# A change to a kernel

A Trainium2 kernel in raw Bass. Each change is traced through the code before it is run; then its result is given, and at the end why.

## The inputs

From the reference program:

~~~python
D_MODEL = 1024
BATCH = 1
SEQ = 1024
DEPTH = 1
CHUNK = 64
D_MIX = D_MODEL
D_MLSTM = D_MIX // 2
D_POOL = D_MIX - D_MLSTM
N_MLSTM_HEADS = 4
HEAD_DIM = D_MLSTM // N_MLSTM_HEADS
POOL_WINDOWS = (2, 4, 8, 16)
N_POOL_GROUPS = len(POOL_WINDOWS)
POOL_GROUP_DIM = D_POOL // N_POOL_GROUPS
CONV_WIDTH = 4
D_FF = 4 * D_MODEL
OFF_Q = 0
OFF_K = OFF_Q + D_MLSTM
OFF_V = OFF_K + D_MLSTM
OFF_G = OFF_V + D_MLSTM
OFF_O = OFF_G + 2 * N_MLSTM_HEADS
OFF_P = OFF_O + D_MLSTM
D_IN = OFF_P + D_POOL
ALPHA = (2.0 * DEPTH) ** 0.25
BETA = (8.0 * DEPTH) ** -0.25
LN_EPS = 1e-5
_first_inputs = first_inputs
_narrow_inputs = first_inputs
N_META = 16
Q_BLOCK = 128
D_CONV = 512
CONV_WIDTH_2 = 31
N_HEADS = 8
QK_NOPE = 64
QK_ROPE = 32
V_HEAD = 64
D_ATTN = N_HEADS * V_HEAD
Q_LORA = 384
KV_LORA = 256
ROPE_THETA = 10000.0
D_MIX_2 = D_CONV + D_ATTN
D_IN_2 = 2 * D_CONV + Q_LORA + KV_LORA + QK_ROPE
D_FF_2 = 2816
FFN_CONV_WIDTH = 3
EPS = 1e-6
NEG = -1e30
D_MIX_3 = 2 * D_MODEL
def setup_inputs(seed=0):
    out = dict(first_inputs(seed))
    for name, value in second_inputs(seed + 1).items():
        if name != "x":
            out[name + "_2"] = value
    for name, value in third_inputs(seed + 2).items():
        if name != "x":
            out[name + "_3"] = value
    return out
def setup_inputs(seed=0):
    import zlib
    import numpy as np
    out = dict(_drawn_inputs(seed))
    spreads = {}
    factors = {}
    for name, (base, spread) in spreads.items():
        noise = np.random.default_rng([zlib.crc32(name.encode()), seed]).standard_normal(out[name].shape)
        drawn = base * np.exp(spread * noise) if base else spread * noise
        out[name] = __import__('jax').numpy.asarray(drawn.astype(out[name].dtype))
    for name, factor in factors.items():
        out[name] = (out[name] * factor).astype(out[name].dtype)
    return out
~~~

## The kernel

This version passes the check below. Parts that the changes do not touch are left out, as marked.

~~~python
from contextlib import ExitStack
import numpy as np
import concourse.bass as bass
from concourse import mybir
P = 128
S = 1024
D = 1024
DC = D // P
META = 16
WIDE = 1044
PITCH = 1152
F32, F32R = mybir.dt.float32, mybir.dt.float32r
ACT, ALU, AX = mybir.ActivationFunctionType, mybir.AluOpType, mybir.AxisListType
ALPHA = 2.0 ** 0.25
LN_EPS, EPS = 1e-5, 1e-6
# ... lines 16 to 49 left out
        self.key, self.first, self.width, self.cols = key, first, width, cols
        self.slot, self.freed, self.done, self.tiles = slot, (slot, freed), None, 0
class Lane:
# ... lines 53 to 58 left out
    def settle(self):
        if self.tail is not None:
            self.wait_ge(*self.tail)
# ... lines 62 to 70 left out
    def tt(self, out, a, b, op, inc=None):
        self.mark(self.e.tensor_tensor(out, a, b, op), inc)
    def ts(self, out, a, s1, s2, op0, op1, inc=None):
# ... lines 74 to 77 left out
    def stt(self, out, a, s, b, op0, op1, inc=None):
        self.mark(self.e.scalar_tensor_tensor(out, a, s, b, op0, op1), inc)
    def scan(self, out, a, b, first, op0, op1, inc=None):
        self.mark(self.e.tensor_tensor_scan(out, a, b, first, op0, op1), inc)
    def reduce(self, out, a, op, inc=None, negate=False):
        self.mark(self.e.tensor_reduce(out, a, AX.X, op, negate=negate), inc)
    def reciprocal(self, out, a, inc=None):
        self.mark(self.e.reciprocal(out, a), inc)
    def dcopy(self, out, a, inc=None):
        self.mark(self.e.tensor_copy(out, a), inc)
    def memset(self, out, value, inc=None):
        self.mark(self.e.memset(out, value), inc)
    def act(self, out, a, func, bias=0.0, scale=1.0, accum=None, inc=None):
        if accum is None:
            self.mark(self.e.activation(out, a, func, bias=bias, scale=scale), inc)
        else:
            self.mark(self.e.activation(out, a, func, bias=bias, scale=scale, accum_out=accum), inc)
    def copy(self, out, a, inc=None):
        self.mark(self.e.copy(out, a), inc)
    def mm(self, products, inc, transpose=False):
# ... lines 98 to 121 left out
class Core:
    def __init__(self, nc, ctx, dram):
# ... lines 124 to 146 left out
        self.tiny = sb("tiny", [P, 4])
        self.ps = ctx.enter_context(nc.psum_tensor("psum", [P, 8, 512], F32))
# ... lines 149 to 167 left out
    def real(self, m):
        return self.res[:, m, META:META + S]
    def claim(self, key, width, cols, parts=1):
        before = []
# ... lines 172 to 184 left out
    def product(self, t, key, chunks, hi, lo, pieces, ready, parts=1, claimed=None):
        p, before = claimed or self.claim(key, len(pieces), pieces[0][1], parts)
# ... lines 187 to 190 left out
        for i, (t0, m) in enumerate(pieces):
# ... lines 192 to 216 left out
        before = []
# ... lines 218 to 235 left out
        before = [(self.slots[at], self.slot_uses[at])]
# ... lines 237 to 256 left out
    def product_by_piece(self, t, key, chunks, hi, lo, pieces, ready, parts, bank):
        block0 = len(self.blocks)
        self.blocks += chunks
        for i, (t0, m) in enumerate(pieces):
# ... lines 261 to 273 left out
    def moving_product(self, t, key, chunks, hi, lo, starts, ready):
# ... lines 275 to 279 left out
        for n, t0 in enumerate(starts):
# ... lines 281 to 299 left out
    def cast(self, a, tiles_done):
        while self.cast_next < min(tiles_done + 3, N_TILES):
            n = self.cast_next
            a.wait_ge(self.w_landed[n % 3], 16 * (n // 3 + 1))
            if n >= 3:
                a.wait_ge(*self.tile_used[n - 3])
            a.copy(self.w_hi[n % 3][:, :, :], self.w_raw[n % 3][:, :, :], inc=self.w_rounded)
            self.cast_next += 1
    def pool(self, g):
        for n in range(N_TILES):
            g.wait_ge(self.w_landed[n % 3], 16 * (n // 3 + 1))
            g.wait_ge(self.w_rounded, n + 1)
            for i in range(4):
                b = slice(BLOCKS // 4 * i, BLOCKS // 4 * (i + 1))
                g.tt(self.w_lo[n % 3][:, b, :], self.w_raw[n % 3][:, b, :], self.w_hi[n % 3][:, b, :].bitcast(F32),
                     ALU.subtract, inc=self.w_ready)
    def load(self, d, tiles_done):
        while self.load_next < min(tiles_done + 6, N_TILES):
            n = self.load_next
            if n >= 3:
                d.wait_ge(self.w_ready, 4 * (n - 2))
# ... lines 321 to 329 stand in the diff
        v.stt(scratch, sums, n * eps, scratch, ALU.add, ALU.mult, inc=sums_taken)
        v.settle()
        v.ts(scratch, scratch, -0.5 / n, 1.5, ALU.mult, ALU.add)
        v.settle()
        v.tt(out, out, scratch, ALU.mult, inc=inc)
        v.settle()
    def ones_of(self, view, pieces, banks):
        return [(self.ps[:, b, 0:m], self.ones[:, :], view[:, t0:t0 + m], True, True) for b, (t0, m) in zip(banks, pieces)]
class HalfNorm:
    ADDED = {0: 5, 1: 5, 4: 7, 5: 5}
    def sums(self, u):
        return sum(8 - self.ADDED.get(w, 0) for w in range(u))
    def adds(self, u):
        return sum(self.ADDED.get(w, 0) for w in range(u))
    def __init__(self, core):
        self.k = core
        s = core.s
        self.total, self.summed, self.mean = s("norm_total"), s("norm_summed"), s("norm_mean")
        self.centred, self.square, self.squares_summed = s("norm_centred"), s("norm_square"), s("norm_squares_summed")
        self.guess, self.scaled = s("norm_guess"), s("norm_scaled")
        self.added = s("norm_square_added")
# ... lines 351 to 358 left out
    def act_mean(self, a, u, mean):
        a.wait_ge(self.summed, u + 1)
        a.act(mean, self.k.ps[:, 4 + u % 2, :], ACT.Copy, scale=1.0 / D, inc=self.mean)
# ... lines 362 to 367 left out
    def act_square_of(self, a, u, k, x, total, squares):
        a.wait_ge(self.centred, 8 * u + k + 1)
        a.wait_ge(self.squares_summed, self.sums(u))
# ... lines 371 to 376 left out
    def act_square(self, a, u, k, x, squares):
        n = len(squares)
        a.wait_ge(self.centred, 8 * u + k + 1)
        a.wait_ge(self.squares_summed, self.sums(u) + max(k - n + 1, 0))
# ... lines 381 to 383 left out
        v.tt(x, x, mean, ALU.subtract, inc=self.centred)
    def act_guess(self, a, u, root, eps):
        a.wait_ge(self.squares_summed, self.sums(u + 1))
        self.k.root_guess(a, root, self.k.ps[:, 6 + u % 2, :], D, eps, self.guess)
    def dve_root(self, v, u, root, tmp, eps):
        v.wait_ge(self.guess, u + 1)
        self.k.root_newton(v, root, tmp, self.k.ps[:, 6 + u % 2, :], D, eps)
    def dve_scale(self, v, u, k, x, gain, root):
        v.stt(x, x, self.k.column(gain, k), root, ALU.mult, ALU.mult, inc=self.scaled)
# ... lines 393 to 395 left out
        v.ts(x, x, self.k.column(shift, k), None, ALU.add, None, inc=self.scaled)
class Mixer1:
# ... lines 398 to 452 left out
    def pe_first(self, t):
        k, products = self.k, []
        for key, cols in ((("gates",), [(0, OFF_G, 4), (32, OFF_G + 4, 4)]), (("q", 0), 0)):
# ... lines 456 to 461 left out
        for c in range(8):
            t.wait_ge(self.x_ready, c + 1)
            for p, tile in products:
                t.wait_ge(k.w_ready, 4 * tile + c // 2 + 1)
                w = k.w_hi[tile % 3][:, c, :], k.w_lo[tile % 3][:, c, :]
                for i, (t0, m) in enumerate(TWO):
# ... lines 468 to 489 left out
    def pe_attend(self, t, h, fill):
        k, ps = self.k, self.k.ps
        advance(fill, self.FILL[0])
        for r, row in enumerate((self.row_m, self.row_am)):
# ... lines 494 to 519 left out
        for i, (half, j, t0, w) in enumerate(self.BLOCKS_OF):
# ... lines 521 to 546 left out
        k, ps = self.k, self.k.ps
# ... lines 548 to 597 left out
    def act_prepare(self, a, h):
# ... lines 599 to 601 left out
        for i, dst in enumerate((self.q_t, self.k_t)):
# ... lines 603 to 608 left out
    def act_attend(self, a, h):
        k, ps = self.k, self.k.ps
# ... lines 611 to 614 left out
        for g in range(2):
            a.wait_ge(self.mixed, h)
            a.wait_ge(self.spread, 4 * h + 2 + g + 1)
            a.act(self.floor[:, g * 512:(g + 1) * 512], ps[:, 4 + g, :], ACT.Exp, scale=-1.0, inc=self.spread_out)
        def exp(i):
            pr = self.prob[:, (i % 2) * 512:(i % 2) * 512 + self.BLOCKS_OF[i][3]]
            a.wait_ge(self.shifted, 12 * h + i + 1)
            a.act(pr, pr, ACT.Exp, scale=-1.0, inc=self.exped)
        exp(0)
        for i, (half, *_) in enumerate(self.BLOCKS_OF):
# ... lines 625 to 634 left out
        sums = ps[:, 6:8, :]
        a.wait_ge(self.h_sum, h + 1)
        a.act(halves_of(self.floor[:, 0:S]), sums, ACT.Copy, scale=1.0 / P, inc=self.h_mean)
# ... lines 638 to 641 left out
        k.root_guess(a, halves_of(self.m_bc[:, 0:S]), sums, P, LN_EPS, self.h_guess)
        self.act_products(a, ("root", h))
    def act(self, a):
        k = self.k
        self.act_at = [0]
        k.cast(a, -2)
        for c in range(8):
            a.wait_ge(self.x_landed[c], 16)
            a.copy(k.x_hi[:, c, 0:S], k.res[:, c, 0:S], inc=self.x_rounded)
            if c == 0:
                k.cast(a, -1)
        k.cast(a, 0)
        e_row = self.work[0:4, 1, 0:S]
        self.act_products(a, "gates")
        a.wait_ge(self.size_f, 1)
        a.act(e_row, e_row, ACT.Exp, scale=-1.0)
        a.settle()
        a.wait_ge(k.ones_set, 1)
        a.act(e_row, e_row, ACT.Ln, bias=k.tiny[0:4, 2:3], inc=self.softplus)
        self.act_products(a, ("head", 0))
        self.act_prepare(a, 0)
        for h in range(H1):
            self.act_attend(a, h)
            self.act_products(a, ("head", h + 1))
            if h + 1 < H1:
                self.act_prepare(a, h + 1)
        a.wait_ge(*k.products["pool", self.POOLS[-1]].done)
        for i, c in enumerate(self.ORDER):
            if c < 4:
                a.wait_ge(self.mixed, c + 1)
                a.copy(k.x_hi[:, c, 0:S], self.mix[:, c, 0:S], inc=self.m_rounded)
            else:
                g, n = c - 4, self.POOLS.index(c - 4)
                a.wait_ge(self.pool_mm, n + 1)
                a.act(halves_of(k.x_hi[:, c, 0:S]), k.ps[:, 4 + 2 * (n % 2):6 + 2 * (n % 2), :], ACT.Copy,
                      scale=k.column("pool_scale", g), inc=self.m_rounded)
# ... lines 678 to 727 left out
    def dve_attend(self, v, h):
        k, ps = self.k, self.k.ps
# ... lines 730 to 739 left out
        for i, (half, j, t0, w) in enumerate(self.BLOCKS_OF):
# ... lines 741 to 770 left out
        k.root_newton(v, halves_of(self.m_bc[:, 0:S]), halves_of(self.prob[:, 0:S]), ps[:, 6:8, :], P, LN_EPS)
# ... lines 772 to 776 left out
    def dve(self, v):
        k, ps, work = self.k, self.k.ps, self.work
        self.dve_at = [0]
        v.memset(k.tiny[:, 0:1], LN_EPS)
        v.memset(k.tiny[:, 1:2], EPS)
        v.memset(k.tiny[:, 2:3], 1.0)
# ... lines 783 to 807 left out
        v.tt(B, i_row, A, ALU.subtract, inc=self.rows)
        v.settle()
        v.scan(M, one_row, B, 0.0, ALU.mult, ALU.max, inc=self.rows)
        v.settle()
        v.tt(AM, A, M, ALU.add, inc=self.rows)
# ... lines 813 to 821 left out
        for i, c in enumerate(self.ORDER):
# ... lines 823 to 831 left out
class Ffn1:
# ... lines 833 to 835 left out
    def __init__(self, core, mixer, norm):
        self.k, self.mixer, self.norm, s = core, mixer, norm, core.s
# ... lines 838 to 847 left out
        halves = lambda part, slot: [plain[:, part, slot, 512 * i:512 * i + 512] for i in range(2)]
        self.mean, self.root, self.root_tmp, *self.squares = halves(1, 4) + halves(1, 5) + halves(0, 4)
        self.root2b = self.total[:, 0:512]
        self.mean2, self.root2, *self.part2 = [self.tmp[:, i, 512 * j:512 * j + 512] for i in range(2) for j in range(2)]
        *self.squares2, self.root_tmp2 = [core.x_plain[:, 1, c, META + 512:META + S] for c in range(4)]
# ... lines 853 to 856 left out
        self.event = {e: i for i, e in enumerate(self.events)}
# ... lines 858 to 861 left out
        self.x2_squares = [self.part2[0], self.part2[1]] + [self.total2[:, META + 512 * i:META + 512 * i + 512] for i in range(2)]
    def sp(self, d):
# ... lines 864 to 866 left out
        for i in range(4):
            d.dma(k.res[:, 2 * i:2 * i + 2, META:META + S], dram["x"][2 * i:2 * i + 2].rearrange("k p t -> p k t"), self.x_again[i])
        k.load(d, k.at["norm 2"][0])
        d.wait_ge(*k.products["ff1", FF1 - 1, None].done)
        d.dma(k.res[:, :, 0:META], dram["meta"], self.meta)
        for i in range(2):
# ... lines 873 to 875 left out
            c0, c1 = (0, META + 512) if i == 0 else (META + 512, WIDE)
# ... lines 877 to 879 left out
    def pe_out_first(self, t):
# ... lines 881 to 889 left out
        for n, c in enumerate(self.ORDER):
# ... lines 891 to 934 left out
    def pe_project_four(self, t):
        k, ks, products = self.k, self.rows_of(7), []
        order = [(m, c) for m in range(2) for c in range(5)] + [(0, 5), (1, 5)] + [(m, c) for m in range(2, 4) for c in range(6)]
        block0, before = len(k.blocks), k.uses(0, 1)
# ... lines 939 to 942 left out
        for n, (m, c) in enumerate(order):
# ... lines 944 to 971 left out
    def pe(self, t):
# ... lines 973 to 991 left out
        halves = k.uses(0, 1, 2, 3)
        first_use = {0: halves[0:2], 1: halves[2:4]}
# ... lines 994 to 1010 left out
        t.mm([(k.ps[:, 7, 0:META], k.ones[:, :], self.part2[0][:, META * c:META * c + META], c == 0, c == 7) for c in range(8)],
# ... lines 1012 to 1059 left out
    def act_norm(self, a, u, squares, mean, root, name, eps, apply):
        i, cols = u % 2, slice(512 * (u % 2), 512 * (u % 2) + 512)
# ... lines 1062 to 1072 left out
        self.norm.act_guess(a, u, root, eps)
# ... lines 1074 to 1077 left out
    def act(self, a):
        k = self.k
        self.act_at = [len(k.finished[:k.at["mixed"][1]])]
        def apply_1(c, cols, x):
            a.act(x, x, ACT.Identity, bias=k.column("ln1_b", c))
# ... lines 1083 to 1086 left out
        for i in range(2):
            self.act_norm(a, i, self.squares, self.mean, self.root, "1", LN_EPS, apply_1)
# ... lines 1089 to 1095 left out
        for c in range(8):
            a.act(k.x_hi[:, c, 0:META], k.res[:, c, 0:META], ACT.Copy, scale=k.column("mix_norm_g_2", c), inc=self.edge_rounded)
        a.act(self.part2[0][:, 0:8 * META].rearrange("p (k t) -> p k t", k=8), k.res[:, :, 0:META], ACT.Square, inc=self.edge_square)
        self.act_products(a, "project 7")
        a.wait_ge(self.edge_summed, 1)
        a.copy(self.total2[:, 0:META], k.ps[:, 7, 0:META])
        def apply_2(half, c):
# ... lines 1103 to 1105 left out
            if half == 0:
                a.act(x, x, ACT.Identity, bias=k.column("ln2_b", c))
                a.settle()
            a.act(k.x_hi[:, c, META + cols.start:META + cols.stop], x, ACT.Copy, scale=k.column("mix_norm_g_2", c), inc=self.x2_rounded)
# ... lines 1110 to 1117 left out
        self.norm.act_guess(a, 2, self.root2, LN_EPS)
# ... lines 1119 to 1125 left out
        self.norm.act_guess(a, 3, self.root2b, LN_EPS)
# ... lines 1127 to 1168 left out
    def dve_norm(self, v, u, mean, root, tmp, name, gain, eps, split):
        i, cols = u % 2, slice(512 * (u % 2), 512 * (u % 2) + 512)
# ... lines 1171 to 1181 left out
        self.norm.dve_root(v, u, root, tmp, eps)
# ... lines 1183 to 1188 left out
    def dve(self, v):
# ... lines 1190 to 1195 left out
        for i in range(2):
            self.dve_norm(v, i, self.mean, self.root, self.root_tmp, "1", "ln1_g", LN_EPS, split_1)
# ... lines 1198 to 1203 left out
        v.memset(k.res[:, :, META + S:WIDE], 0.0)
        for x in (k.x_hi, k.x_lo):
            v.memset(x[:, :, META + S:WIDE].bitcast(F32), 0.0)
        for c in range(8):
            v.wait_ge(self.edge_rounded, c + 1)
            v.stt(k.x_lo[:, c, 0:META], k.res[:, c, 0:META], k.column("mix_norm_g_2", c), k.x_hi[:, c, 0:META].bitcast(F32),
# ... lines 1210 to 1217 left out
        def split_2(half, c):
            real = slice(META + 512 * half, META + 512 * half + 512)
# ... lines 1220 to 1229 left out
        self.norm.dve_root(v, 2, self.root2, self.root_tmp2, LN_EPS)
# ... lines 1231 to 1241 left out
        self.norm.dve_root(v, 3, self.root2b, self.root_tmp2, LN_EPS)
# ... lines 1243 to 1251 left out
CHUNKS2 = [(h, p, b) for h in range(H2) for p, (_, _, tiles) in enumerate(PIECES2) for b in range(tiles[-1] + 1)]
A_HEAD = len(CHUNKS2) // H2
class Mixer2:
# ... lines 1255 to 1260 left out
    def __init__(self, core, ffn):
# ... lines 1262 to 1273 left out
        self.rms, self.comp_total, self.sig = T[8], T[9], T[10]
# ... lines 1275 to 1286 left out
        self.rope_landed, self.rms_sum, self.rms_guess = s("rope_landed"), s("rms_sum"), s("rms_guess")
# ... lines 1288 to 1300 left out
    def sp(self, d):
        k, dram = self.k, self.k.dram
        d.wait_ge(self.ffn.h0_spilled, 32)
        d.wait_ge(self.rms_guess, 1)
# ... lines 1305 to 1316 left out
    def pe_branch(self, t):
# ... lines 1318 to 1320 left out
        for n, summed in enumerate((1, 8, 13)):
# ... lines 1322 to 1330 left out
    def act_sums(self, a, n, out, scale):
        for r, (t0, m) in zip(self.u_ring[n], THREE):
            a.wait_ge(self.filled, r + 1)
            a.act(out[:, t0:t0 + m], self.k.ps[:, 3 + r % 3, 0:m], ACT.Copy, scale=scale, inc=self.copied)
    def act_branch(self, a):
# ... lines 1336 to 1340 left out
        for c, (ready, freed) in enumerate(((2, 0), (3, 0), (5, 4), (7, 6))):
# ... lines 1342 to 1344 left out
        for n in range(2):
# ... lines 1346 to 1357 left out
            for c in range(4):
                a.act(M[c], M[c], ACT.Silu, scale=k.column("conv_ln_g_2", c), bias=k.column("conv_ln_b_2", c), inc=self.u_step_a)
# ... lines 1360 to 1423 left out
        p, before = k.claim(key, 3, 348)
# ... lines 1425 to 1428 left out
    def pe_idle(self, t, n):
        for _ in range(n):
            t.e.matmul(self.k.ps[:, 6, 0:P], self.k.ones[:, :], self.k.ident[:, :], start=True, stop=True, skip_group_check=True)
# ... lines 1432 to 1476 left out
    def pe_values(self, t):
        k = self.k
        yield from k.moving_product(t, "v2", [("w_ukv_2", c * P, P, [(0, 2 * j * P + 64, 64), (64, (2 * j + 1) * P + 64, 64)])
                                              for c in range(2) for j in range(4)],
                                    [k.x_hi[:, 3 + c, :] for c in range(2)], [k.x_lo[:, 3 + c, :] for c in range(2)],
                                    [0] + [META + n * P for n in range(8)], lambda c: (self.p_ready, c + 1))
# ... lines 1483 to 1503 left out
    def first_key(self, i):
        return META + (i - 1) * P if i else 0
    def first_col(self, i):
        return META if i in (4, 8) else 0
    def scores(self, i):
        b, nk = (0 if i > 4 else 2), META + i * P - self.first_col(i)
# ... lines 1510 to 1512 left out
    def pe_score(self, t, h, i):
# ... lines 1514 to 1525 left out
        nk = META + i * P - k0
        edges = sorted({0, nk} | {e for e in (512,) if e < nk})
        products = [(out[:, c:e], q[0:QK, q0:q0 + P], keys[0:QK, k0 + c:k0 + e], True, True) for c, e in zip(edges, edges[1:])]
        if i == 1:
            small = self.small_scores()
            products += [(small[:, 16 * x:16 * x + 16], q[0:QK, self.first_key(j):self.first_key(j) + P], keys[0:QK, 0:META], True, True)
                         for x, j in enumerate(self.SMALL)]
        t.mm(products, self.scored)
    def pe_row(self, t, h, p):
# ... lines 1535 to 1538 left out
        for i in PIECES2[p][2]:
            w = P if i else META
# ... lines 1541 to 1544 left out
    def chunk(self, c):
# ... lines 1546 to 1548 left out
        return slice(0, P if b else META), q0, t0 + m - q0
# ... lines 1550 to 1579 left out
        r, bank = self.pe_ring(t, (self.inverted, u + 1))
        self.sums_ring.append(r)
        t.wait_ge(self.o_copied, u + 1)
        raw = self.o_raw[u % 2]
        t.mm([(self.k.ps[0:w, bank, x:x + 1], raw[64:65, x * P:x * P + w], self.k.ident[64:65, 64:65], True, True)
              for x, w in self.columns(u)], self.filled, transpose=True)
    def pe_spread(self, t, u):
        r, bank = self.pe_ring(t, (self.o_out, u + 1))
        self.spread_ring.append(r)
        t.wait_ge(self.inverted, u + 1)
        t.mm([(self.k.ps[0:64, bank, x * P:x * P + w], self.inverse[0:w, u % 2, x:x + 1].broadcast_to([w, 64]), self.k.ident[0:w, 0:w], True, True)
              for x, w in self.columns(u)], self.filled, transpose=True)
    def pe(self, t):
        k = self.k
        self.ring_freed, self.copies, self.items, self.u_ring = [], 0, 0, []
        self.rows, self.chunk_ring, self.sums_ring, self.spread_ring = {}, [], [], []
        branch = self.pe_branch(t)
        self.pe_first(t)
        k.label(("a", 0))
        self.pe_gate(t, 1)
        for i in (3, 4):
# ... lines 1601 to 1607 stand in the diff
        self.pe_ones(t, ("q rms",), self.comp_total, self.row_total, 3, self.rms_sum)
        for c in (2, 3):
            self.pe_gate(t, c)
        advance(branch, self.early_taps())
        k.label("latents")
        self.pe_idle(t, 12)
        drain(self.pe_values(t))
        drain(self.pe_keys(t, 0))
        drain(self.pe_queries(t, 0))
        k.label("heads")
        self.pe_idle(t, 12)
        for i in self.SCORE_AT.values():
            self.pe_score(t, 0, i)
        for p in range(3):
            self.pe_row(t, 0, p)
        self.pe_chunk(t, 0)
        self.pe_chunk(t, 1)
        for c in range(len(CHUNKS2)):
            h, s = divmod(c, A_HEAD)
            if s == 0:
                fill = self.pe_next_head(t, h + 1) if h + 1 < H2 else iter(())
# ... lines 1629 to 1649 left out
            t.wait_ge(*freed)
        for n, first in (("uo", 0), ("oo", 4)):
            for m in range(8):
                drain(k.product(t, (n, m), [block_of("w_out_2", first + c, m * P) for c in range(4)],
                                lambda c: k.hi_rows[:, first + c, :], lambda c: k.lo_rows[:, first + c, :], SPACED,
                                lambda c, i: [(self.m_ready, first + c + 1)]))
            if n == "uo":
                self.pe_ones(t, ("o rms",), self.A[3], self.o_total, 3, self.rms_sum)
        k.label("out 2")
    def act_root(self, a, key, out, nth, n):
        p = self.k.products[key]
        a.wait_ge(self.rms_sum, nth - 1)
        self.k.root_guess(a, thirds_of(out), self.k.view(p), n, EPS, self.rms_guess)
    def rms_parts(self):
        return [(lambda x: halves_of(x[:, META:META + S]), self.k.ps[:, 6:8, :]), (lambda x: x[:, 0:META], self.total[:, 0:META])]
    def act_gate(self, a, c):
        p = self.k.products["gate", c]
        self.k.cast(a, p.tiles)
        if c == 0:
            for name, out in (("gate", self.sig), ("a", self.u_pad[:, 0, CONV2 - 1:])):
                p = self.k.products[name, 0]
# ... lines 1671 to 1680 stand in the diff
        a.act(self.sig, self.sig, ACT.Sigmoid, inc=self.gate_sig)
        self.k.cast(a, self.k.products["a", c].tiles)
    def act_squares(self, a, rows):
        k = self.k
        for n, i in enumerate(rows):
            p = k.products["c", i]
            k.cast(a, p.tiles)
            a.wait_ge(*p.freed)
            a.wait_ge(*k.products["a", 1].freed)
            if n > 1:
                a.wait_ge(self.row_total, 2)
            a.act(self.sig if n else self.comp_total, self.T[i], ACT.Square, inc=self.row_square)
    def act_products(self, a, name):
        k = self.k
        for p in k.since(self.act_at, name):
            kind, n, i = p.key if len(p.key) == 3 else (*p.key, None)
            k.cast(a, p.tiles)
            a.wait_ge(*p.done)
            cols = None if i is None else slice(THREE[i][0], THREE[i][0] + THREE[i][1])
            bank = k.ps[:, p.first, :]
            if kind == "v2":
                rows = slice(0, P if n else META)
                a.wait_ge(self.p_ready, 2)
                a.copy(self.v_t[rows, n, :, 0:64], bank[rows, :].rearrange("p (h c) -> p h c", h=H2), inc=p)
            elif kind == "keys":
# ... lines 1706 to 1708 left out
                for x in range(2):
                    rows = bank[64 * x:64 * x + 64, 0:p.cols]
                    a.act(self.keys[(2 * n + x) % 3][0:64, cols], rows, ACT.Copy, scale=QK ** -0.5)
                    a.act(self.keys_r[x][0:64, cols], rows, ACT.Copy, scale=QK ** -0.5, inc=p if x else None)
# ... lines 1713 to 1719 left out
    def act_round(self, a, h):
# ... lines 1721 to 1723 left out
        a.copy(self.q_r[0:QK, 0:META + S], self.q_t[h % 2][0:QK, 0:META + S], inc=self.q_rounded)
# ... lines 1725 to 1728 left out
    def act_exp(self, a, c):
# ... lines 1730 to 1733 left out
        if self.diagonal(c) is None:
            a.act(probs[rows, 0:m], scores[rows, 0:m], ACT.Exp, inc=self.copied)
        else:
            a.act(probs[0:64, 0:64], scores[0:64, 0:64], ACT.Exp)
            a.act(probs[:, 64:m], scores[:, 64:m], ACT.Exp, inc=self.copied)
# ... lines 1739 to 1744 left out
    def act_o_row(self, a, c):
# ... lines 1746 to 1752 left out
        a.act(spaced_of(k.hi_rows[:, 4 + c, :], 348), thirds_of(self.M[4 + c]), ACT.Copy, scale=k.column("attn_out_g_2", c),
              inc=self.m_rounded)
    def act(self, a):
# ... lines 1756 to 1761 left out
        self.act_root(a, ("kv rms",), self.T[11], 2, 2 * P)
        self.act_squares(a, (0, 1, 2))
        a.wait_ge(self.part, 2)
        self.act_root(a, ("q rms",), self.T[11], 3, 3 * P)
# ... lines 1766 to 1769 left out
        for n, i in enumerate((3, 4, 0, 1, 2)):
# ... lines 1771 to 1801 left out
        self.act_root(a, ("o rms",), self.A[0], 4, 4 * P)
# ... lines 1803 to 1811 left out
    def act_out_row(self, a, m):
        k = self.k
        a.wait_ge(*k.products["uo" if m < 4 else "oo", 7].done)
        a.act(spaced_of(k.hi_rows[:, m, :], 342), thirds_of(k.res[:, m, META - 2:META + S]), ACT.Copy, scale=k.column("ffn_norm_g_2", m),
              inc=self.n_rounded)
    def dve_root(self, v, key, out, scratch, nth, n):
        p = self.k.products[key]
        v.wait_ge(self.rms_guess, nth)
        v.settle()
        self.k.root_newton(v, thirds_of(out), thirds_of(scratch), self.k.view(p), n, EPS, sums_taken=p)
    def dve_gate(self, v, c, branch):
        k = self.k
        p = k.products["gate", c]
        if c == 0:
            all_of = slice(0, META + S)
            root, scratch = self.rms[:, all_of], self.M[2][:, all_of]
            v.wait_ge(self.rms_guess, 1)
            v.memset(self.rms[:, META + S:WIDE], 1.0)
# ... lines 1830 to 1832 left out
            for cols, sums in self.rms_parts():
                v.stt(cols(self.M[2]), sums, D * EPS, cols(self.M[2]), ALU.add, ALU.mult)
            v.settle()
            v.ts(scratch, scratch, -0.5 / D, 1.5, ALU.mult, ALU.add)
# ... lines 1837 to 1840 left out
            v.tt(self.sig, self.sig, self.rms, ALU.mult, inc=self.gate_scaled)
        else:
            v.wait_ge(*p.done)
            v.settle()
            v.tt(thirds_of(self.sig), k.view(p), thirds_of(self.rms), ALU.mult, inc=p)
        advance(branch, self.TAPS["gate"][c][0])
        v.wait_ge(self.gate_sig, c + 1)
        v.tt(self.sig, self.sig, self.rms, ALU.mult)
# ... lines 1849 to 1857 left out
    def dve_row(self, v, i, n):
# ... lines 1859 to 1863 left out
        v.tt(thirds_of(self.T[i]), k.view(p), thirds_of(self.rms), ALU.mult, inc=p)
# ... lines 1865 to 1868 left out
    def dve_normed(self, v, key, rows, nth, name):
        self.dve_root(v, key, self.T[11], self.sig, nth, len(rows) * P)
        for n, i in enumerate(rows):
            v.stt(self.T[i], self.T[i], self.k.column(name, n), self.T[11], ALU.mult, ALU.mult, inc=self.part)
    def dve_rotate_keys(self, v):
# ... lines 1874 to 1883 left out
        v.stt(out[64:96, :], out[64:96, :], QK ** -0.5, self.rms[64:96, :], ALU.mult, ALU.mult)
# ... lines 1885 to 1898 left out
    def dve_heads(self, v):
# ... lines 1900 to 1910 left out
        v.memset(self.mix[:, 4:8, META + S:WIDE], 0.0)
    def dve_max(self, v, n):
# ... lines 1913 to 1918 left out
        seen = META + i * P - self.first_col(i) - 64
# ... lines 1920 to 1954 left out
    def dve_out_row(self, v, m):
# ... lines 1956 to 1958 left out
        v.stt(lo, thirds_of(k.res[:, m, META - 2:META + S]), k.column("ffn_norm_g_2", m), hi.bitcast(F32), ALU.mult, ALU.subtract,
              inc=self.n_ready)
    def dve(self, v):
# ... lines 1962 to 1967 left out
        for n, i in enumerate((3, 4)):
# ... lines 1969 to 1972 left out
        self.dve_normed(v, ("kv rms",), (3, 4), 2, "kv_norm_g_2")
        advance(branch, self.TAPS["kv"])
        for n, i in enumerate((0, 1, 2)):
            self.dve_row(v, i, n)
            advance(branch, self.TAPS["row"][i])
        self.dve_normed(v, ("q rms",), (0, 1, 2), 3, "q_norm_g_2")
# ... lines 1979 to 1982 left out
        for n, i in enumerate((3, 4, 0, 1, 2)):
# ... lines 1984 to 2014 left out
        self.dve_root(v, ("o rms",), self.A[0], self.A[1], 4, 4 * P)
# ... lines 2016 to 2030 left out
class Ffn2:
    RING = 5
    DOWN = [(3, 1), (6, 3), (0, 0)]
    def __init__(self, core, mixer):
        self.k, self.mixer, s = core, mixer, core.s
        with ExitStack() as ctx:
# ... lines 2037 to 2040 left out
            self.rms = core.sbuf("ffn_rms", [P, WIDE], ctx=ctx)
            self.gains = core.sbuf("gains_3", [P, 8], ctx=ctx)
        self.sums = self.conv[:, :, :].rearrange("p a b -> p (a b)")[:, 0:WIDE]
        self.guess, self.convolved, self.silu, self.gated = s("ffn_rms_guess"), s("up_convolved"), s("up_silu"), s("up_gated")
# ... lines 2045 to 2052 left out
        self.group_of = {k: g for g, (_, ks) in enumerate(self.groups) for k in ks}
    def sp(self, d):
        self.k.load(d, self.k.at["ffn 2"][0])
    def pe(self, t):
# ... lines 2057 to 2062 left out
        for g, (js, ks) in enumerate(self.groups):
# ... lines 2064 to 2089 left out
    def pe_rows(self, t):
# ... lines 2091 to 2094 left out
        p, before = k.claim(("up", 0, 0), 3, 342)
# ... lines 2096 to 2098 left out
        for c in range(8):
# ... lines 2100 to 2102 left out
            for i, (t0, m) in enumerate(FFN2):
# ... lines 2104 to 2108 left out
    def pe_square_sum(self, t):
# ... lines 2110 to 2112 left out
        k.claim_banks(("h rms",), 6, 2, 348, 3)
        t.wait_ge(self.mixer.h_total, 7)
        t.mm(k.ones_of(self.mixer.T[8], THREE, (6, 7, 0)), self.mixer.rms_sum)
    def pe_second(self, t):
# ... lines 2117 to 2120 left out
        before = k.uses(0)
# ... lines 2122 to 2124 left out
        for i in (1, 2, 0):
            t0, m = FFN2[i]
            if i == 0:
                t.wait_ge(*k.products["h rms",].freed)
# ... lines 2129 to 2134 left out
    def pe_first_two(self, t, g, ks):
# ... lines 2136 to 2141 left out
        before = [k.uses(slot) for _, slot in places]
        for m, (first, slot) in enumerate(places):
            products.append(k.claim_banks(("down", g, m), first, 2, 512, slot))
        k.kind, k.turn = 2, 1
        for n, (m, c) in enumerate(order):
# ... lines 2147 to 2151 left out
            for i, (t0, cols) in enumerate(TWO):
# ... lines 2153 to 2155 left out
    def act(self, a):
        k = self.k
        a.wait_ge(self.mixer.rms_sum, 4)
        p, sums = k.products["h rms",], thirds_of(self.sums)
        a.copy(sums[:, 2, :], k.ps[:, 0, 0:348])
        a.copy(sums[:, 0:2, :], k.view(p), inc=p)
        a.settle()
        k.root_guess(a, thirds_of(self.rms[:, :]), thirds_of(self.sums), D, EPS, self.guess)
        for g, (js, ks) in enumerate(self.groups):
            last = g == len(self.groups) - 1
            for j in js:
                for i in range(2):
                    k.cast(a, k.products["up", j, i].tiles)
                a.wait_ge(self.convolved, j + 1)
                a.act(self.conv[:, 0, :], self.conv[:, 0, :], ACT.Silu, inc=self.silu)
                a.wait_ge(self.gated, j + 1)
                if j >= self.RING:
                    a.wait_ge(*k.products["down", self.group_of[j - self.RING], 7].done)
                a.copy(self.h_hi[:, j % self.RING, :], self.conv[:, 0, :], inc=self.h_rounded)
            for m in range(8):
                k.cast(a, k.products["down", g, m].tiles)
                if last:
                    x = k.real(m)
                    a.wait_ge(self.h_ready, FF2)
                    a.wait_ge(*k.products["down", g, m].freed)
                    a.wait_ge(self.total, 2 * (m - 1))
                    a.act(self.up[:, 0, 0:S] if m else self.conv[:, 0, :], x, ACT.Square, inc=self.square)
                    a.act(self.up[:, 1, 0:S] if m else self.conv[:, 1, :], x, ACT.Square, scale=k.column("final_norm_g_2", m), inc=self.square)
                    a.wait_ge(*k.products["up", FF2 - 1, 1].done)
                    a.act(k.x_hi[:, m, 0:S], x, ACT.Copy, scale=self.gains[:, m:m + 1], inc=self.x3_rounded)
    def dve(self, v):
        k = self.k
        scratch = self.up[:, :, :].rearrange("p a b -> p (a b)")[:, 0:WIDE]
        v.wait_ge(self.guess, 1)
        v.tt(self.gains[:, :], k.vec[:, VCOL["final_norm_g_2"]:VCOL["final_norm_g_2"] + 8],
             k.vec[:, VCOL["pre_norm_g_3"]:VCOL["pre_norm_g_3"] + 8], ALU.mult)
        k.root_newton(v, thirds_of(self.rms[:, :]), thirds_of(scratch), thirds_of(self.sums), D, EPS)
        for g, (js, ks) in enumerate(self.groups):
            last = g == len(self.groups) - 1
            for j in js:
                for i in range(2):
# ... lines 2197 to 2201 left out
                    v.tt(thirds_of(up), k.view(p), thirds_of(self.rms[:, META - 2:META + S]), ALU.mult, inc=p)
# ... lines 2203 to 2232 left out
class Mixer3:
    FILL_TOTAL, FILL_V, FILL_NORM, FILL_SGU, FILL_FIRST, FILL_STEP, FILL_SUM, FILL_ROOT, FILL_TURN, FILL_KEYS = 6, 4, 2, 6, 3, 2, 4, 6, 32, 8
    SCALE, TAU = P ** -0.5, 1.0 / 16.0
    def __init__(self, core, ffn, norm):
        self.k, self.ffn, self.norm, ffn.next = core, ffn, norm, self
# ... lines 2238 to 2249 left out
        self.rms, self.tmp, self.rms2 = W[0], W[1], W[2]
        self.w_s, self.b_s = T[6].rearrange("p (g t) -> p g t", g=8), T[7]
        self.total, self.mean, self.root, self.lr, self.sp_t = W[3], W[4], T[0], T[5], T[3]
# ... lines 2253 to 2256 left out
        self.guess, self.scale_ready, self.x_scaled, self.spilled = s("x3_root_guess"), s("x3_scale"), s("x3_scaled"), s("x3_spilled")
# ... lines 2258 to 2272 left out
    def sp(self, d):
# ... lines 2274 to 2278 left out
        d.dma(dram["spill_3"][:, :, 0:S], k.res[:, :, META:META + S], self.spilled)
# ... lines 2280 to 2290 left out
    def pe_two_values(self, t):
# ... lines 2292 to 2297 left out
        for c in range(8):
            for p, before, tile in products:
# ... lines 2300 to 2305 left out
                for i, (t0, m) in enumerate(TWO):
# ... lines 2307 to 2327 left out
        ps = self.k.ps
# ... lines 2329 to 2333 left out
        k, ps = self.k, self.k.ps
# ... lines 2335 to 2378 left out
    def pe_update(self, t, h, c):
        ps, n, rows = self.k.ps, c // 2, slice(64 * (c % 2), 64 * (c % 2) + 64)
# ... lines 2381 to 2384 left out
        t.mm([(ps[:, 7, i * P:(i + 1) * P], self.kd_tok[rows, n * P:(n + 1) * P], v[rows, n * P:(n + 1) * P], True, True)
              for i, v in enumerate(self.v)], self.kv)
    def pe_scores(self, t, h, n):
        cols = slice(n * P, (n + 1) * P)
# ... lines 2389 to 2395 left out
    def pe_gla(self, t, first):
        k, ps = self.k, self.k.ps
        drain(first)
        k.label(("next", 0))
        for h in range(H3):
# ... lines 2401 to 2425 left out
            for n in range(8):
# ... lines 2427 to 2431 left out
                for i, v in enumerate(self.v):
# ... lines 2433 to 2487 left out
            a.copy(dst[:, half * 512:(half + 1) * 512], self.k.ps[:, 6 + half, :], inc=self.turned_out)
    def act_vt(self, a, g):
        for half in range(2):
            a.wait_ge(self.vt_turned, 2 * g + half + 1)
            a.wait_ge(self.spatial, g - 1)
            a.copy(self.vt[g % 2][:, half * 512:(half + 1) * 512], self.k.ps[:, 6 + half, :], inc=self.vt_ready)
    def act_sgu(self, a):
        k, ps = self.k, self.k.ps
        self.act_products(a, "v3")
        for u in (4, 5):
            self.norm.act_mean(a, u, self.mean[:, 512 * (u - 4):512 * (u - 3)])
            if u == 4:
                self.act_products(a, "v3 sum")
            self.act_products(a, ("v3 mean", u))
            for g in range(8):
                self.norm.act_square_of(a, u, g, self.M[g][:, 512 * (u - 4):512 * (u - 3)], self.T[u - 1][:, 512:1024],
                                        [self.T[3][:, 0:512], self.T[4][:, 0:512]])
                if u == 4:
                    self.act_products(a, ("v3 square", u, g))
                else:
                    k.cast(a, k.at["v3 square", u, g][0])
# ... lines 2509 to 2518 stand in the diff
                a.wait_ge(self.norm.scaled, 32 + 2 * g + i + 1)
                a.act(self.M[g][:, cols], self.M[g][:, cols], ACT.Identity, bias=k.column("a_ln_b_3", g), inc=self.v_normed)
            if g == 1:
                self.act_vt(a, 0)
        for g in range(8):
            if g:
                self.act_vt(a, g)
            else:
                self.act_products(a, "v3 normed")
            self.act_products(a, ("sgu", g))
            self.act_products(a, ("sgu end", g))
    def act_gla(self, a):
        k, ps = self.k, self.k.ps
        self.act_products(a, ("next", 0))
        for h in range(H3):
            a.wait_ge(self.b_out, 2 * h)
            self.act_turned(a, self.v[0], 3 * h)
            a.wait_ge(self.size, h + 1)
            a.act(self.e_t, self.e_t, ACT.Exp, scale=-1.0)
            a.settle()
            a.act(self.e_t, self.e_t, ACT.Ln, bias=k.tiny[:, 2:3], inc=self.soft)
            a.wait_ge(self.b_ready, h + 1)
            a.act(self.ends[:, :], self.chunks(self.b_t)[:, :, CHUNK - 1:CHUNK].rearrange("p c l -> p (c l)"), ACT.Exp, scale=self.TAU)
            a.wait_ge(self.less, h + 1)
            a.act(self.e_t, self.kd, ACT.Exp, scale=self.TAU, inc=self.grown)
            a.act(self.ke, self.kd, ACT.Exp, scale=-self.TAU, inc=self.grown)
            a.act(self.qb, self.b_t, ACT.Exp, scale=self.TAU, inc=self.grown)
            a.wait_ge(self.less_end, h + 1)
            a.act(self.kd, self.kd, ACT.Exp, scale=self.TAU, inc=self.grown)
# ... lines 2548 to 2591 left out
        k, cols = self.k, slice(0, S) if half is None else slice(512 * half, 512 * half + 512)
# ... lines 2593 to 2604 left out
    def act(self, a):
        k, ps = self.k, self.k.ps
        self.act_at, self.activated = [k.at["ffn 2"][1]], {}
        k.cast(a, k.at["ffn 2"][0])
        a.wait_ge(self.ffn.moments, 2)
        k.root_guess(a, halves_of(self.rms), ps[:, 4:6, :], D, EPS, self.guess)
        a.wait_ge(self.scale_ready, 1)
        k.root_guess(a, self.rms2, self.tmp, D, EPS, self.guess)
        self.act_sgu(a)
        self.act_gla(a)
# ... lines 2615 to 2644 left out
    def dve_normed(self, v, c):
        x = self.k.real(c)
        v.stt(x, x, self.k.column("final_norm_g_2", c), self.rms, ALU.mult, ALU.mult, inc=self.x_scaled)
# ... lines 2648 to 2654 left out
    def dve_sgu(self, v):
        k, ps = self.k, self.k.ps
# ... lines 2657 to 2684 left out
        for g in range(8):
            r = g % 2
            self.dve_products(v, ("sgu", g))
            bias = self.b_s[:, g * P:(g + 1) * P].unsqueeze(1).broadcast_to([P, 8, P])
            v.settle()
            v.wait_ge(self.spatial, g + 1)
            v.tt(self.sp_t.rearrange("p (n t) -> p n t", n=8), ps[:, 4:6, :].rearrange("p a (n t) -> p (a n) t", t=P), bias, ALU.add,
# ... lines 2692 to 2700 left out
        ps = self.k.ps
# ... lines 2702 to 2717 left out
        k, ps = self.k, self.k.ps
# ... lines 2719 to 2796 left out
        k, cols = self.k, slice(0, S) if half is None else slice(512 * half, 512 * half + 512)
# ... lines 2798 to 2803 left out
        root, scratch, cols = self.lr[:, 512:1024], self.lr[:, 0:512], slice(512 * i, 512 * i + 512)
# ... lines 2805 to 2826 left out
    def dve(self, v):
        k, ps = self.k, self.k.ps
        self.dve_at = [k.at["ffn 2"][1]]
        v.wait_ge(self.guess, 1)
        v.settle()
        k.root_newton(v, halves_of(self.rms), halves_of(self.tmp), ps[:, 4:6, :], D, EPS)
        v.tt(self.tmp, self.rms, self.rms, ALU.mult)
# ... lines 2834 to 2837 left out
        v.wait_ge(self.guess, 2)
        v.settle()
        k.root_newton(v, self.rms2, self.W[3], self.tmp, D, EPS)
        v.tt(self.rms2, self.rms2, self.rms, ALU.mult)
        self.dve_sgu(v)
        self.dve_gla(v)
class Out3:
    A_ROWS = [2, 3, 4, 0, 1, 5, 6, 7]
    ROWS = [0, 1, 2, 3, 4, 5, 10, 11, 12, 6, 7, 8, 9, 13, 14, 15]
    def __init__(self, core, mixer, out):
# ... lines 2848 to 2860 left out
        self.guess, self.finished = s("y_guess"), s("y_finished")
        self.x3_back = [s(f"x_landed{4 + i}") for i in range(4)]
        self.stored = [s(f"stored{i}") for i in range(4)]
    def sp(self, d):
# ... lines 2865 to 2868 left out
        for n, c in enumerate(self.A_ROWS):
# ... lines 2870 to 2980 left out
    def act(self, a):
        k = self.k
        self.act_at = [k.at["last sum"][1]]
        k.cast(a, k.at["mix 3"][0])
        self.act_products(a, "half 3")
        a.wait_ge(self.summed, 1)
        k.root_guess(a, self.root(0)[0], k.ps[:, 6, :], D, EPS, self.guess)
        self.act_products(a, "rest 3")
        for c in range(8):
            self.act_products(a, ("post", c))
        self.act_products(a, "end")
        a.wait_ge(self.summed, 2)
        k.root_guess(a, self.root(1)[0], k.ps[:, 7, :], D, EPS, self.guess)
# ... lines 2994 to 3001 left out
    def dve_post(self, v, i):
        k = self.k
        root, scratch = self.root(i)
        v.wait_ge(self.guess, i + 1)
        v.settle()
        k.root_newton(v, root, scratch, k.ps[:, 6 + i, :], D, EPS)
# ... lines 3008 to 3027 left out
        norm = HalfNorm(core)
# ... lines 3029 to 3062 left out
def weight_array(blocks, inputs):
    w = np.zeros((N_TILES, P, BLOCKS, P), np.float32)
    for i, (name, row, rows, cols) in enumerate(blocks):
# ... lines 3066 to 3082 left out
def kernel(**inputs):
# ... lines 3084 to 3090 left out
    arrays = {
# ... lines 3092 to 3095 left out
        "meta": inputs["meta_tokens_2"].T.reshape(DC, P, META).transpose(1, 0, 2),
# ... lines 3097 to 3111 left out
    return np.ascontiguousarray(r.results[0]["out_dram"].reshape(D, S).T)[None]
~~~

## The check

Each version is built for the chip and then run in the instruction-level simulator with its race detector on. The run must end, and the outputs must be finite and agree with the reference within bounds. A version can fail by a data race, a semaphore race, a deadlock, NaN or inf, wrong values, a read of memory that it has not written, or a refusal by the build. The simulator fills memory that was never written with NaN and refuses most reads of bytes that still belong to an earlier tile.

## Change 1, to the kernel above

~~~diff
--- before.py
+++ after.py
@@ -321,9 +321,7 @@
             d.dma(self.w_raw[n % 3][:, :, :], self.dram["w"][n], self.w_landed[n % 3])
             self.load_next += 1
     def root_guess(self, a, out, sums, n, eps, inc):
-        a.act(out, sums, ACT.Ln, bias=self.tiny[:, 0:1] if eps == LN_EPS else self.tiny[:, 1:2], scale=1.0 / n)
-        a.settle()
-        a.act(out, out, ACT.Exp, scale=-0.5, inc=inc)
+        a.act(out, sums, ACT.Abs_reciprocal_sqrt, bias=self.tiny[:, 0:1] if eps == LN_EPS else self.tiny[:, 1:2], scale=1.0 / n, inc=inc)
     def root_newton(self, v, out, scratch, sums, n, eps, inc=None, sums_taken=None):
         v.tt(scratch, out, out, ALU.mult)
         v.settle()
@@ -1601,7 +1599,7 @@
             self.pe_in(t, ("c", i), 1024 + i * P)
         self.pe_in(t, ("rot",), [(64, 1664, 32), (96, 1680, 16), (112, 1664, 16)])
         self.pe_ones(t, ("kv rms",), self.comp_total, self.row_total, 1, self.rms_sum)
-        self.pe_idle(t, 16)
+        self.pe_idle(t, 10)
         for i in (0, 1, 2):
             self.pe_in(t, ("c", i), 1024 + i * P)
         self.pe_idle(t, 12)
@@ -1671,10 +1669,9 @@
                 a.wait_ge(*p.done)
                 a.copy(thirds_of(out), self.k.view(p), inc=p)
             a.wait_ge(self.ffn.x2_summed, 16)
-            for cols, sums in self.rms_parts():
-                a.act(cols(self.rms), sums, ACT.Ln, bias=self.k.tiny[:, 1:2], scale=1.0 / D)
-            a.settle()
-            a.act(self.rms[:, 0:META + S], self.rms[:, 0:META + S], ACT.Exp, scale=-0.5, inc=self.rms_guess)
+            for i, (cols, sums) in enumerate(self.rms_parts()):
+                a.act(cols(self.rms), sums, ACT.Abs_reciprocal_sqrt, bias=self.k.tiny[:, 1:2], scale=1.0 / D,
+                      inc=self.rms_guess if i == 1 else None)
             a.wait_ge(self.gate_scaled, 1)
         else:
             a.wait_ge(*p.freed)
@@ -2509,10 +2506,7 @@
         halves = [slice(0, 512), slice(512, 1024)]
         for i, cols in enumerate(halves):
             a.wait_ge(self.norm.squares_summed, self.norm.sums(5 + i))
-            a.act(self.root[:, cols], ps[:, 6 + i, :], ACT.Ln, bias=k.tiny[:, 1:2], scale=1.0 / D)
-        a.settle()
-        for cols in halves:
-            a.act(self.root[:, cols], self.root[:, cols], ACT.Exp, scale=-0.5, inc=self.norm.guess)
+            a.act(self.root[:, cols], ps[:, 6 + i, :], ACT.Abs_reciprocal_sqrt, bias=k.tiny[:, 1:2], scale=1.0 / D, inc=self.norm.guess)
         self.act_products(a, "v3 gate")
         for g in range(8):
             for i, cols in enumerate(halves):
~~~

### Trace

1. The hunks, in order.
- `root_guess`: `Ln`, `a.settle()` and `Exp` become one `ACT.Abs_reciprocal_sqrt` with the same bias, scale and `inc`. It touches every `out` and `sums` pair passed by its callers.
- `Mixer2.pe`: `pe_idle(t, 16)` becomes `pe_idle(t, 10)`, that is, six fewer matmuls into bank 6, columns 0:128.
- `Mixer2.act_gate`, `c == 0`: two `Ln`, a settle and one wide `Exp` become two direct root activations. The increment of `rms_guess` sits on `i == 1`.
- `Mixer3.act_sgu`: two `Ln`, a settle and two `Exp` become one root activation per half, each incrementing `norm.guess`. Banks 6 and 7 and `self.root` columns 0:512 and 512:1024 are touched.

2. Value of the new guess. The old result is exp(-0.5 * ln(sums/n + eps)) = 1/sqrt(sums/n + eps). The new function is 1/sqrt(|sums/n + eps|). The sums at the printed sites are sums of squares plus a positive eps, so the absolute value changes nothing. `root_newton` squares the guess and forms `(sums + n*eps) * out^2`. It then applies `-0.5/n` and `+1.5` and multiplies by `out`. For guess error e this leaves about -1.5 e^2, so a guess error of 1e-3 leaves 1.5e-6. The formula is consistent.

3. Is the new function and its operand form legal? The Trainium skill on the ScalarE engine warns of accuracy for enum members `Rsqrt` and `Reciprocal`. It does not say how accurate `Abs_reciprocal_sqrt` is or whether it is refused. The name is neither of the two warned of. Bias is a [128,1] slice of `tiny`, as before, and scale is an immediate. Input is fp32 from PSUM or SBUF, and output is SBUF. Operand placement is therefore the same as the removed `Ln`. A small risk on support and precision stays open; the printed Newton step squares down any moderate error where it follows.

4. The settle removed from `root_guess`. It existed because `Exp` read `out` written by `Ln`. The new instruction never reads `out`. Do inputs need it? In `Ffn2.act`, two `a.copy` calls fill `sums`, and `a.settle()` stands before the call and remains. In `Mixer3.act` the second call reads `self.tmp`, produced by DVE, after `a.wait_ge(self.scale_ready, 1)`. In `Out3` and the half norms the inputs are PSUM banks, with `summed` or `squares_summed` waited first. `out` and `sums` are separate buffers in each printed call. Input ordering closes.

5. Could that settle have protected a later ScalarE read of an earlier ScalarE write? In `Mixer1.act_attend`, the mean goes to `floor` with `h_mean`, then the guess goes to `m_bc`. The printed continuation `act_products` does not read `floor` directly. In `apply_2`, the in-place `Identity` is followed by its own `a.settle()` before the rounded copy. `act_squares` reads `T[i]` after `p.freed`, and DVE wrote it with `inc=p`. Some callers' surroundings are left out (1062 to 1077, 1110 to 1125), but no printed read loses its guard.

6. Counts in `root_guess`. Formerly only `Exp` carried `inc`; now the single activation carries it, +1 per call. `Ffn2` DVE waits `guess` 1. `Mixer3` DVE waits 1, then 2. `Out3.dve_post` waits `i + 1`. `HalfNorm.dve_root` waits `u + 1`. All are met by the same calls as before. Each increment fires after PSUM has been read and `out` written, so a DVE read of the same PSUM bank begins after the ScalarE read. That closes bank collision too.

7. `act_gate`, first instruction, i = 0. It reads banks 6 and 7 and writes `rms[:, 16:1040]` without a named increment. The second reads `total[:, 0:16]`, writes `rms[:, 0:16]` and increments `rms_guess` from 0 to 1. DVE does `v.wait_ge(self.rms_guess, 1)` and then uses all of 0:1040. Is the first write covered by the second's increment? The Trainium skill on TensorE says ACT is strict FIFO; it does not separately spell out ACT completion for this pair. The printed code has the same shape in `act_exp`: `probs[0:64, 0:64]` carries no `inc`, and the following activation on `probs[:, 64:m]` carries `copied`. The keys rounding also signals only at the second head, for both. The new pair relies on the same engine property, which the race detector takes there as order. The wait also orders the DVE read of banks 6:8 after activation 0.

8. Coverage and other waiters of `rms_guess`. 16:1040 plus 0:16 is 0:1040, equal to the old `Exp` range. DVE memsets 1040:1044. Newton multiplies over `all_of`. `sp` waits `rms_guess` 1, and `act_root` keeps `nth` 2, 3 and 4; before the kv root the value is still 1. No `rms_guess` threshold shifts. The input `total[:, 0:16]` was read by the old `Ln` at the same position, after `x2_summed` 16, so the producer side is unmoved. The sigmoid still waits `gate_scaled` 1.

9. `pe_idle`. Each trip is a start/stop matmul into bank 6 with no semaphore. Trips 0, 5 and 9 now exist and trips 10 to 15 go. No wait counts them. They read `ones` and `ident`, and their result is not taken by a printed consumer. The retained trips already start at the same queue position, after `pe_ones("kv rms")`, so removal adds no access. PE merely reaches `pe_in("c", 0)` sooner, and that is guarded by its claims. Closed.

10. `act_sgu`. Prior values: units 0 to 3 gave `guess` 4. For i = 0 ScalarE waits `sums(5)` = 8*5 - (5+5+7) = 23, reads bank 6, and `guess` becomes 5. For i = 1 it waits `sums(6)` = 48 - 22 = 26, reads bank 7, and `guess` becomes 6. Final counts match the old ones. A real difference exists: 5 used to imply all squares of unit 5 summed by PE, and now implies only unit 4.

11. Can that earlier 5 break something? A DVE wait on 5 followed by Newton on half 0 would touch `root[:, 0:512]` and bank 6, both finished. PE may be writing bank 7 and ScalarE may read bank 7; these are other banks. The old chain also forces DVE to place its centring of unit 5 before any wait on 5, because `sums(6)` depends on `centred` 48; otherwise the old kernel would have deadlocked. The remaining exposure is a Newton scratch that overlaps the square buffers `T[3]`, `T[4]` while PE still reads them. It also covers a wait on 5 used for both halves. The lines of `dve_sgu` that decide this (2657 to 2684) are left out, so no fault can be taken from them. The two halves' `root` columns are disjoint, and `act_sgu` needs no settle now, since nothing on ScalarE reads `root` back.

12. Weighing. Counts, ranges and operand forms close on printed lines. The riskiest new access is half 0 of `act_sgu`, released earlier than before; for the `root` and PSUM data, `guess` 5 attached to the activation itself closes it. Scratch aliasing there and simulator support or accuracy of the function remain as residual risk. The unsignalled first activation in `act_gate` is covered by the in-order increment on the second. A pass is the likeliest result.

Verdict before the run: it passes the check (chance of passing: 77 in 100).

### Result

The version passed the check.

## Why change 1 passed

A near version produced NaN or inf:

~~~text
NonfiniteError: up_conv_2 has 65774 nonfinite elements, 50.18157958984375%
~~~

From that version to this one:

~~~diff
--- before.py
+++ after.py
@@ -322,7 +322,5 @@
             self.load_next += 1
     def root_guess(self, a, out, sums, n, eps, inc):
-        a.act(out, sums, ACT.Abs_reciprocal_sqrt, bias=self.tiny[:, 0:1] if eps == LN_EPS else self.tiny[:, 1:2], scale=1.0 / n)
-        a.settle()
-        a.act(out, out, ACT.Exp, scale=-0.5, inc=inc)
+        a.act(out, sums, ACT.Abs_reciprocal_sqrt, bias=self.tiny[:, 0:1] if eps == LN_EPS else self.tiny[:, 1:2], scale=1.0 / n, inc=inc)
     def root_newton(self, v, out, scratch, sums, n, eps, inc=None, sums_taken=None):
         v.tt(scratch, out, out, ALU.mult)
@@ -1602,5 +1600,5 @@
         self.pe_in(t, ("rot",), [(64, 1664, 32), (96, 1680, 16), (112, 1664, 16)])
         self.pe_ones(t, ("kv rms",), self.comp_total, self.row_total, 1, self.rms_sum)
-        self.pe_idle(t, 16)
+        self.pe_idle(t, 10)
         for i in (0, 1, 2):
             self.pe_in(t, ("c", i), 1024 + i * P)
@@ -1672,8 +1670,7 @@
                 a.copy(thirds_of(out), self.k.view(p), inc=p)
             a.wait_ge(self.ffn.x2_summed, 16)
-            for cols, sums in self.rms_parts():
-                a.act(cols(self.rms), sums, ACT.Ln, bias=self.k.tiny[:, 1:2], scale=1.0 / D)
-            a.settle()
-            a.act(self.rms[:, 0:META + S], self.rms[:, 0:META + S], ACT.Exp, scale=-0.5, inc=self.rms_guess)
+            for i, (cols, sums) in enumerate(self.rms_parts()):
+                a.act(cols(self.rms), sums, ACT.Abs_reciprocal_sqrt, bias=self.k.tiny[:, 1:2], scale=1.0 / D,
+                      inc=self.rms_guess if i == 1 else None)
             a.wait_ge(self.gate_scaled, 1)
         else:
@@ -2510,8 +2507,5 @@
         for i, cols in enumerate(halves):
             a.wait_ge(self.norm.squares_summed, self.norm.sums(5 + i))
-            a.act(self.root[:, cols], ps[:, 6 + i, :], ACT.Ln, bias=k.tiny[:, 1:2], scale=1.0 / D)
-        a.settle()
-        for cols in halves:
-            a.act(self.root[:, cols], self.root[:, cols], ACT.Exp, scale=-0.5, inc=self.norm.guess)
+            a.act(self.root[:, cols], ps[:, 6 + i, :], ACT.Abs_reciprocal_sqrt, bias=k.tiny[:, 1:2], scale=1.0 / D, inc=self.norm.guess)
         self.act_products(a, "v3 gate")
         for g in range(8):
~~~

The change could most easily break in `root_guess`. `ACT.Ln` followed by `ACT.Exp` with `scale=-0.5` gives 1/sqrt(v), with v = sums/n + eps. `ACT.Abs_reciprocal_sqrt` gives that alone for v > 0, so the `Exp` must go. The new line drops it and moves `inc=inc` onto the only activation; the settle served only that `Exp`'s read of `out`.

The near version changed the function but kept `a.act(out, out, ACT.Exp, scale=-0.5, inc=inc)`. Its guess was exp(-0.5/sqrt(v)). `root_newton` takes one step, g*(1.5 - 0.5*v*g*g), which repairs only a guess near the root. At v = 1 the guess is 0.607 and the step gives about 0.80 instead of 1; at v = 100 it gives about -41.6 instead of 0.1. The message reports 65774 nonfinite elements in `up_conv_2`. The operation that first overflowed is not named; growth of wrongly scaled values is likely.

The deciding rule is arithmetic in the code. `act_gate` and `act_sgu` kept correct `Ln`/`Exp` pairs in the near version; here both functions go together. `rms_guess` rises once, on `i == 1`, and `norm.guess` once per half. Accuracy of the function on a chip: not run.

The trace in hindsight. The forecast was right. Step 2 decided it: it compares exp(-0.5*ln(v)) with 1/sqrt(|v|) and follows the guess through `root_newton`. Step 5 goes beyond the print where it says "The printed continuation `act_products` does not read `floor` directly": only the calls in `Mixer1` are printed, its body is not. Recounted and right: 23 and 26 in step 10, 1040 columns in step 8, six idle matmuls in step 9. Step 2's claim that the sums are sums of squares rests on left-out lines for `self.tmp`; steps 5 and 11 rest on left-out lines too. The result settles, for the simulator, that the function is accepted, accurate enough, and that the earlier `guess` 5 is harmless.

To carry over. When one activation replaces a two-step chain such as `Ln` then `Exp`, check that every remaining step still fits the new intermediate value, and that the increment sits on the last remaining write. A single Newton step does not rescue a guess far from the root.
